# A change to a kernel

A Trainium2 kernel in Tile. Each change is traced through the code before it is run; then its result is given, and at the end why.

## The inputs

From the reference program:

~~~python
D_MODEL = 2048
BATCH = 1
SEQ = 256
DEPTH = 2
GRID_W = 64
CTX_LEN = 256
EPS = 1e-6
NA_HEADS = 8
NA_HEAD_DIM = 128
WIN_R = 8
WIN_C = 16
MLA_HEADS = 8
MLA_Q_RANK = 512
MLA_KV_RANK = 512
MLA_NOPE_DIM = 128
MLA_ROPE_DIM = 64
MLA_V_DIM = 128
MLA_SCALE = (MLA_NOPE_DIM + MLA_ROPE_DIM) ** -0.5
Q_BLOCK = 128
ROPE_BASE = 10000.0
DN_QK_HEADS = 16
DN_V_HEADS = 32
DN_K_DIM = 128
DN_V_DIM = 128
CONV_K = 5
CHUNK = 64
NA_WIDTH = NA_HEADS * NA_HEAD_DIM
MLA_WIDTH = MLA_HEADS * MLA_V_DIM
AB_MIX_WIDTH = NA_WIDTH + MLA_WIDTH
AB_SPLITS = (NA_WIDTH, NA_WIDTH, NA_WIDTH, MLA_Q_RANK, MLA_KV_RANK, MLA_ROPE_DIM, AB_MIX_WIDTH)
AB_IN_WIDTH = sum(AB_SPLITS)
DN_QK_WIDTH = DN_QK_HEADS * DN_K_DIM
DN_MIX_WIDTH = DN_V_HEADS * DN_V_DIM
DN_CONV_WIDTH = 2 * DN_QK_WIDTH + DN_MIX_WIDTH
DN_SPLITS = (DN_CONV_WIDTH, DN_MIX_WIDTH, 2 * DN_V_HEADS, 2 * DN_V_HEADS)
DN_IN_WIDTH = sum(DN_SPLITS)
F32 = jnp.float32
kernel_name = 'hybrid_na_mla_gdn_prefix_trunk'
def setup_inputs(seed: int = 0) -> dict:
    key = jax.random.key(seed)
    ks = iter(jax.random.split(key, 32))
    nrm = lambda shape, scale: jax.random.normal(next(ks), shape, F32) * scale
    ne, no = (DEPTH + 1) // 2, DEPTH // 2
    d = D_MODEL
    dt = jnp.exp(jax.random.uniform(next(ks), (no, 2, DN_V_HEADS), F32, minval=float(np.log(1e-3)), maxval=float(np.log(1e-1))))
    return {
        'x': nrm((BATCH, SEQ, d), 1.0),
        'c': nrm((BATCH, d), 1.0),
        'ctx': nrm((BATCH, CTX_LEN, d), 1.0),
        'c_ctx': nrm((d,), 1.0),
        'ab_w_mod': nrm((ne, d, 3 * d), d ** -0.5),
        'ab_b_mod': nrm((ne, 3 * d), 0.02),
        'ab_norm': 1.0 + nrm((ne, d), 0.1),
        'ab_w_in': nrm((ne, d, AB_IN_WIDTH), d ** -0.5),
        'ab_rpb': nrm((ne, NA_HEADS, 2 * WIN_R - 1, 2 * WIN_C - 1), 0.5),
        'ab_q_norm': 1.0 + nrm((ne, MLA_Q_RANK), 0.1),
        'ab_w_qb': nrm((ne, MLA_Q_RANK, MLA_HEADS * (MLA_NOPE_DIM + MLA_ROPE_DIM)), MLA_Q_RANK ** -0.5),
        'ab_kv_norm': 1.0 + nrm((ne, MLA_KV_RANK), 0.1),
        'ab_w_kvb': nrm((ne, MLA_KV_RANK, MLA_HEADS * (MLA_NOPE_DIM + MLA_V_DIM)), MLA_KV_RANK ** -0.5),
        'ab_w_out': nrm((ne, AB_MIX_WIDTH, d), AB_MIX_WIDTH ** -0.5),
        'dn_w_mod': nrm((no, d, 3 * d), d ** -0.5),
        'dn_b_mod': nrm((no, 3 * d), 0.02),
        'dn_norm': 1.0 + nrm((no, d), 0.1),
        'dn_w_in': nrm((no, d, DN_IN_WIDTH), d ** -0.5),
        'dn_conv': nrm((no, CONV_K, DN_CONV_WIDTH), CONV_K ** -0.5),
        'dn_a_log': jnp.log(jax.random.uniform(next(ks), (no, 2, DN_V_HEADS), F32, minval=1.0, maxval=16.0)),
        'dn_dt_bias': dt + jnp.log(-jnp.expm1(-dt)),
        'dn_o_norm': 1.0 + nrm((no, DN_V_DIM), 0.1),
        'dn_w_out': nrm((no, DN_MIX_WIDTH, d), DN_MIX_WIDTH ** -0.5),
        'final_norm': 1.0 + nrm((d,), 0.1),
    }
def setup_inputs(seed=0):
    import zlib
    import numpy as np
    out = dict(_drawn_inputs(seed))
    spreads = {}
    factors = {'ab_b_mod': 3.918,
     'ab_q_norm': 8.0,
     'ab_kv_norm': 4.017,
     'ab_rpb': 3.858,
     'dn_b_mod': 4.105}
    for name, (base, spread) in spreads.items():
        noise = np.random.default_rng([zlib.crc32(name.encode()), seed]).standard_normal(out[name].shape)
        drawn = base * np.exp(spread * noise) if base else spread * noise
        out[name] = __import__('jax').numpy.asarray(drawn.astype(out[name].dtype))
    for name, factor in factors.items():
        out[name] = (out[name] * factor).astype(out[name].dtype)
    return out
~~~

## The kernel

This version passes the check below. Parts that the changes do not touch are left out, as marked.

~~~python
import math
from contextlib import ExitStack, nullcontext
import concourse.bass as bass
import concourse.tile as tile
from concourse import mybir
from concourse._compat import with_exitstack
F32 = mybir.dt.float32
F32R = mybir.dt.float32r
AF = mybir.ActivationFunctionType
ALU = mybir.AluOpType
AX = mybir.AxisListType
PSUM = bass.MemoryType.PSUM
D = 2048
KT = 16
S = 256
T = 512
EPS = 1e-6
NA_SCALE = 128 ** -0.5
MLA_SCALE = 192 ** -0.5
NEG = -1.0e30
@with_exitstack
def trunk_kernel(ctx: ExitStack, tc: tile.TileContext, g):
    nc = tc.nc
    V, A, PE, P = nc.vector, nc.scalar, nc.tensor, nc.gpsimd
    const = ctx.enter_context(tc.tile_pool(name="const", bufs=1))
    wp = ctx.enter_context(tc.tile_pool(name="wp", bufs=2))
    big = ctx.enter_context(tc.tile_pool(name="big", bufs=1))
    dram = ctx.enter_context(tc.tile_pool(name="dram", bufs=1, space=bass.MemoryType.DRAM))
    mmp = ctx.enter_context(tc.tile_pool(name="mmp", bufs=2, space=PSUM))
    def mm_tile():
        return mmp.tile([128, T], F32, name="mm", tag="mm")
    def scratch(name, shape):
        return dram.tile(shape, F32, name=name, tag=name)
    def cst(name, shape, src=None):
        t = const.tile(shape, F32, name=name, tag=name)
        if src is not None:
            nc.scalar.dma_start(t, src)
        return t
    cc = cst("cc", [128, KT, 2], g["cond"])
    ident = cst("ident", [128, 128], g["ident"])
    ones = cst("ones", [128, 128])
    V.memset(ones, 1.0)
    half = cst("half", [128, 4])
    V.memset(half, -0.5)
    root = cst("root", [128, 4])
    V.memset(root, 0.5)
    epsv = cst("epsv", [128, 4])
    V.memset(epsv, EPS)
    vecs = cst("vecs", [128, 16 * 3 + 8 + 48 * 2 + 1], g["vecs"])
    ab_gain, dn_gain, f_gain = vecs[:, 0:16], vecs[:, 16:32], vecs[:, 32:48]
    q_gain, kv_gain = vecs[:, 48:52], vecs[:, 52:56]
    ab_bmod, dn_bmod = vecs[:, 56:104], vecs[:, 104:152]
    o_gain = vecs[:, 152:153]
    mods = [cst(f"mod{l}", [128, 48, 2]) for l in range(2)]
    Am = [cst(f"Am{l}", [128, KT, 2]) for l in range(2)]
    def load_raw(src, n=1024):
        raw = wp.tile([128, 1024], F32, name="raw", tag="raw", bufs=4)
        nc.sync.dma_start(raw[:, :n], src)
        return raw
    def split(raw, m=1024):
        hi = wp.tile([128, 1024], F32R, name="whi", tag="whi", bufs=3)
        lo = wp.tile([128, 1024], F32R, name="wlo", tag="wlo", bufs=3)
        A.copy(hi[:, :m], raw[:, :m])
        V.tensor_tensor(lo[:, :m], raw[:, :m], hi[:, :m].bitcast(F32), op=ALU.subtract)
        return hi, lo
    def load_split(src, n=2048):
        return [split(load_raw(src[:, c:min(n, c + 1024)], min(1024, n - c)), min(1024, n - c))
                for c in range(0, n, 1024)]
    def dense(ps, w, off, kt, xh, xl, k0=0, sl=slice(0, T), first=True, last=True):
        for k in range(kt):
            c = off + k * 128
            wh, wl = w[c // 1024]
            c = slice(c % 1024, c % 1024 + 128)
            PE.matmul(ps, wh[:, c], xh[:, k0 + k, sl], start=first and k == 0, stop=False)
            PE.matmul(ps, wh[:, c], xl[:, k0 + k, sl], start=False, stop=False)
            end = PE.matmul(ps, wl[:, c], xh[:, k0 + k, sl], start=False, stop=last and k == kt - 1)
        return end.ins
    def dense2(ps, w, off, kt, x, k0=0, first=True, last=True):
        p2 = ps.rearrange("p (c s) -> p c s", c=2)
        for k in range(kt):
            c = off + k * 128
            wh, wl = w[c // 1024]
            c = slice(c % 1024, c % 1024 + 128)
            start, stop = first and k == 0, last and k == kt - 1
            if stop:
                PE.matmul(p2[:, 0], wl[:, c], x[:, 0, k0 + k], start=False, stop=False)
            PE.matmul(p2, wh[:, c], x[:, :, k0 + k], start=start, stop=stop)
            if not stop:
                PE.matmul(p2[:, 0], wl[:, c], x[:, 0, k0 + k], start=False, stop=False)
    def sliced(wsrc, units, k0, n, xh, xl, pst, first, last):
        m = 128 * n
        raw = wp.tile([128, 1024], F32, name="raw", tag="raw", bufs=4)
        for e in range(2):
            nc.sync.dma_start(raw[:, m * e:m * e + m], wsrc[units[e]][:, 128 * k0:128 * k0 + m])
        w = split(raw, 2 * m)
        for e in range(2):
            dense(pst[e], [w], m * e, n, xh, xl, k0=k0, first=first, last=last)
    mod_loads = []
    def adaln(l, ps, pm, tp, order, bufs=3, after=None):
        wm, bmod, gain = ((g["ab_wm"], ab_bmod, ab_gain), (g["dn_wm"], dn_bmod, dn_gain))[l]
        for f0, n in order:
            ch, m = f0 // 4, 128 * n
            pmod = ps.tile([128, 512], F32, name="pmod", tag=pm[0], bufs=1)
            for kg in range(4):
# ... lines 105 to 107 left out
                if half == 0:
                    raw = [tp.tile([128, 1024], F32, name="mraw", tag="mraw", bufs=bufs) for _ in range(4 * m // w)]
# ... lines 110 to 121 left out
            acc = tp.tile([128, 512], F32, name="macc", tag="mraw", bufs=bufs)
            V.tensor_copy(acc[:, :m], pmod[:, :m])
            pt = ps.tile([128, 4, 128], F32, name="pmt", tag=pm[1], bufs=1)
# ... lines 125 to 135 left out
    def adaln_lanes(l, ps, pm, tp, chunks, after=None):
        wm, bmod, gain = ((g["ab_wm"], ab_bmod, ab_gain), (g["dn_wm"], dn_bmod, dn_gain))[l]
        for ch in chunks:
            acc = tp.tile([128, 2, 512], F32, name="lacc", tag="lacc", bufs=1)
            for kg in range(4):
                for i in range(2):
                    raw = tp.tile([128, 2, 512], F32, name="mraw", tag="mraw", bufs=3)
# ... lines 143 to 154 left out
            pt = ps.tile([128, 4, 2], F32, name="pml", tag=pm, bufs=1)
            for j in range(4):
                for s in range(2):
                    PE.matmul(pt[:, j, s:s + 1], acc[:, s, j * 128:j * 128 + 128], ones[:, 0:1], start=True, stop=True)
            f = slice(4 * ch, 4 * ch + 4)
            md = mods[l][:, f]
            V.tensor_tensor(md, pt, bmod[:, f].unsqueeze(2).broadcast_to([128, 4, 2]), op=ALU.add)
            if 4 <= ch < 8:
                f = slice(4 * ch - 16, 4 * ch - 12)
                V.tensor_scalar(Am[l][:, f], md, 1.0, None, op0=ALU.add)
                V.tensor_tensor(Am[l][:, f], Am[l][:, f], gain[:, f].unsqueeze(2).broadcast_to([128, 4, 2]), op=ALU.mult)
            yield
    def steps(it, n=1000):
        for _ in range(n):
            if next(it, it) is it:
                break
    def rstd_bcast(squares, nb, dim, ps, tag, tp, sq_tag="sq"):
        ss = ps.tile([128, 4], F32, name="ss", tag=tag, bufs=1)
        for tb in range(nb):
            for i, t in enumerate(squares[tb]):
                PE.matmul(ss[:, tb:tb + 1], t, ones[:, 0:1], start=i == 0, stop=i == len(squares[tb]) - 1)
        ms = tp.tile([128, 4], F32, name="ms", tag="ms")
        V.tensor_scalar(ms[:, :nb], ss[:, :nb], 1.0 / dim, EPS, op0=ALU.mult, op1=ALU.add)
        rs = tp.tile([128, 4], F32, name="rs", tag="rs")
        P.tensor_tensor(rs[:, :nb], ms[:, :nb], half[:, :nb], op=ALU.pow)
        dg = tp.tile([128, 4, 128], F32, name="dg", tag=sq_tag)
        rb = ps.tile([128, 512], F32, name="rb", tag=tag, bufs=1)
# ... lines 182 to 184 left out
        return rb
    def blocks_of(*tiles, n=T):
        return [[t[:, c:c + 128] for t in tiles] for c in range(0, n, 128)]
    def add_squares(acc, srcs, first, tp, n=T, sq_tag="sq", last=False):
        sq = acc if first else tp.tile([128, T], F32, name="sq", tag=sq_tag)
        m = n // len(srcs)
        for i, x in enumerate(srcs):
            A.activation(sq[:, i * m:(i + 1) * m], x, AF.Square)
        if not first and not last:
            V.tensor_tensor(acc[:, :n], acc[:, :n], sq[:, :n], op=ALU.add)
        return sq
    def modulate(l, src, rb, hh, hl, tp, ks=range(KT)):
        for k in ks:
            h = tp.tile([128, T], F32, name="mh", tag="mh", bufs=3)
# ... lines 199 to 210 left out
    def parts_tile(name):
        return big.tile([128, 2, KT, T], F32R, name=name, tag="hx")
    hx = parts_tile("hx")
    hh, hl = hx[:, 0], hx[:, 1]
    x1d = scratch("x1d", [128, KT, S])
    wab = g["ab_w"]
    abx = tc.alloc_tile_pool(name="abx", bufs=1)
    cond = abx.tile([128, KT, 32], F32, name="cond", tag="cond")
    xA = abx.tile([128, KT, S], F32, name="xA", tag="xA")
    xB = abx.tile([128, KT, S], F32, name="xB", tag="xB")
    NS, NP, MB = 16, 4, 7
    TR = 2
    with tc.tile_pool(name="s0", bufs=2) as tp, tc.tile_pool(name="s0p", bufs=1, space=PSUM) as ps:
        V.memset(cond, 0.0)
        A.activation(cond[:, :, 0:2], cc, AF.Silu)
        xs = ((xA, g["xT"]), (xB, g["cT"]))
        for j in range(0, KT, 4):
            for x, src in xs:
                nc.sync.dma_start(x[:, j:j + 4], src[:, j:j + 4])
        xq = tp.tile([128, 6, 4, S], F32, name="xq", tag="zs", bufs=1)
        sums = [xq[:, 0], xq[:, 1]]
        for j in range(0, KT, 4):
            for i, (x, _) in enumerate(xs):
                sq = xq[:, i if j == 0 else 2 + (j // 2 + i) % 4]
                A.activation(sq, x[:, j:j + 4], AF.Square)
                if j > 0:
                    V.tensor_tensor(sums[i], sums[i], sq, op=ALU.add)
        for t in sums:
            V.tensor_tensor(t[:, 0:2], t[:, 0:2], t[:, 2:4], op=ALU.add)
            V.tensor_tensor(t[:, 0], t[:, 0], t[:, 1], op=ALU.add)
        rb = rstd_bcast([b for t in sums for b in blocks_of(t[:, 0], n=S)], 4, D, ps, "pz3", tp)
        rbs = tp.tile([128, T], F32, name="rbs", tag="rbs", bufs=1)
        V.tensor_copy(rbs, rb)
        pz = [ps.tile([128, T], F32, name=f"pz{i}", tag=f"pz{i}") for i in range(NP)]
        zs = tp.tile([128, NS - NP, T], F32, name="zs", tag="zs", bufs=1)
        GROUPS = [(0, 1), (1, 1), (2, 2),(4,2),(6,2), (8, 4), (12, 4)]
        def mods_of(j):
            k0, n = GROUPS[j]
            return adaln(0, ps, ("pmod", "aux"), tp, [(k0, n), (16 + k0, n)], bufs=MB)
        def modulate_of(j, r=rbs):
            k0, n = GROUPS[j]
            modulate(0, lambda k, s: (xA, xB)[s][:, k], r, hh, hl, tp, range(k0, k0 + n))
# ... lines 253 to 270 left out
        go = [abx.tile([128, KT, S], F32, name="goA", tag="xA"), abx.tile([128, KT, S], F32, name="goB", tag="xB")]
# ... lines 272 to 275 left out
    with tc.tile_pool(name="ab", bufs=2, reuse_waits="tile") as tp, \
            tc.tile_pool(name="abp", bufs=2, space=PSUM, reuse_waits="tile") as ps:
        u, last_mm = NS, None
        mr = tc.alloc_tile_pool(name="mr", bufs=2)
        def later(pool, parts, after=None):
            for l, chunks, lanes in parts:
                if lanes:
                    yield from adaln_lanes(l, ps, "pm", pool, chunks, after)
                else:
                    yield from adaln(l, ps, ("pm", "pm"), pool, [(4 * ch, 4) for ch in chunks], after=after)
        ahead, pace = later(mr, ((0, range(8, 12), 1), (1, (0, 1), 1))), 1
        def unit(xh, xl, src=None):
            nonlocal u, last_mm
            if src is None:
                src = wab[u]
                u += 1
            p = mm_tile()
            for c in range(0, 2048, 1024):
                last_mm = dense(p, load_split(src[:, c:c + 1024], 1024), 0, 8, xh, xl, k0=c // 128, first=c == 0, last=c > 0)
                steps(ahead, pace)
            return p
# ... lines 297 to 300 left out
        def parts(src, name, n=T, scale=1.0, pool=None, bufs=1):
            t = (pool or tp).tile([128, 2, n], F32R, name=name, tag=name, bufs=bufs)
            both(t[:, 0], t[:, 1], src, scale)
            return t
        def both(hi, lo, src, scale=1.0):
            if scale == 1.0:
                A.copy(hi, src)
                V.tensor_tensor(lo, src, hi.bitcast(F32), op=ALU.subtract)
            else:
                A.mul(hi, src, scale)
                V.scalar_tensor_tensor(lo, src, scale, hi.bitcast(F32), op0=ALU.mult, op1=ALU.subtract)
        def product(ps, a, b, first, last):
            for i, (x, y) in enumerate(((0, 0), (0, 1), (1, 0))):
                PE.matmul(ps, a(x), b(y), start=first and i == 0, stop=last and i == 2)
        def attend(qT, kT, vT, h, bias=None, rope=None):
            pv = ps.tile([128, 4, 128], F32, name="pv", tag="tr", bufs=TR)
            for b in range(4):
                PE.transpose(pv[:, b], vT[:, b * 128:(b + 1) * 128], ident)
            vt = parts(pv.rearrange("p b d -> p (b d)"), "vt")
            po = ps.tile([128, T], F32, name="po", tag="st", bufs=1)
            for s in range(2):
                nk = 4 if s == 0 else 2
                c0 = 0 if s == 0 else S
                N = nk * 128
                PT = tp.tile([128, 2, 4, S], F32R, name="PT", tag="PT", bufs=1)
                for qb in range(2):
                    q0 = s * S + qb * 128
                    sp = ps.tile([128, T], F32, name="sp", tag="sp")
                    product(sp[:, :N], lambda i: qT[:, i, q0:q0 + 128], lambda i: kT[:, i, c0:T], True, rope is None)
                    if rope is not None:
                        qr, kr = rope
                        product(sp[:, :N], lambda i: qr[i][:, q0:q0 + 128], lambda i: kr[i][:, c0:T], False, True)
                    if s == 0 and bias is not None:
                        V.tensor_tensor(sp[:, :S], sp[:, :S], bias[:, qb], op=ALU.add)
                    mx = tp.tile([128, 1], F32, name="mx", tag="mx")
                    V.tensor_reduce(mx, sp[:, :N], axis=AX.X, op=ALU.max, negate=True)
                    pr = tp.tile([128, T], F32, name="pr", tag="pr")
                    sm = tp.tile([128, 1], F32, name="sm", tag="sm")
                    A.activation(pr[:, :N], sp[:, :N], AF.Exp, bias=mx, accum_out=sm)
                    rc = tp.tile([128, 1], F32, name="rc", tag="rc")
                    V.reciprocal(rc, sm)
                    V.tensor_scalar(pr[:, :N], pr[:, :N], rc, None, op0=ALU.mult)
                    pt = ps.tile([128, 4, 128], F32, name="pt", tag="tr", bufs=TR)
                    for b in range(nk):
                        PE.transpose(pt[:, b], pr[:, b * 128:(b + 1) * 128], ident)
                    qs = slice(qb * 128, (qb + 1) * 128)
                    both(PT[:, 0, :nk, qs], PT[:, 1, :nk, qs], pt[:, :nk])
                for b in range(nk):
                    c = (b if s == 0 else 2 + b) * 128
                    product(po[:, s * S:(s + 1) * S], lambda i: vt[:, i, c:c + 128], lambda i: PT[:, i, b],
                            b == 0, b == nk - 1)
                V.tensor_tensor(go[s][:, h], po[:, s * S:(s + 1) * S], go[s][:, h], op=ALU.mult)
        def keep(p, name):
            t = tp.tile([128, T], F32, name=name, tag=name, bufs=1)
            A.copy(t, p)
            return t
        def na_head(h):
            bias = tp.tile([128, 2, S], F32, name="bias", tag="bias")
            nc.sync.dma_start(bias, g["rpb"][h])
            qT = parts(unit(hh, hl), "qT", scale=NA_SCALE)
            kT = parts(unit(hh, hl), "kT")
            vT = keep(unit(hh, hl), "vT")
            return qT, kT, vT, h, bias
        for h in range(7):
            attend(*na_head(h))
            steps(ahead, 0)
        steps(ahead)
        mr.release()
        cr = tc.alloc_tile_pool(name="cr", bufs=1, reuse_waits="tile")
        craw = cr.tile([128, 8, T], F32, name="craw", tag="craw")
        rbl = []
        rbl2 = tp.tile([128, 2, T], F32, name="rbl", tag="vt", bufs=1)
        for i in range(2):
            qacc = rbl2[:, i]
            for j in range(4 * i, 4 * i + 4):
                A.copy(craw[:, j], unit(hh, hl))
                sq = add_squares(qacc, (craw[:, j],), j == 4 * i, tp, last=j == 4 * i + 3)
            rb = rstd_bcast(blocks_of(qacc, sq), 4, 512, ps, "pm", tp)
            V.tensor_copy(qacc, rb)
            rbl.append(qacc)
        krp = unit(hh, hl)
        rt = tp.tile([128, 2 * S + 128], F32, name="ropet", tag="ropet", bufs=1)
        nc.scalar.dma_start(rt, g["ropet"])
        cosT, sinT, perm = rt[:, :S], rt[:, S:2 * S], rt[:, 2 * S:]
        def roped(p, scale, parts_of):
            out = tp.tile([128, T], F32, name="rope", tag="rope", bufs=1)
            if scale == 1.0:
                A.copy(out, p)
            else:
                A.mul(out, p, scale)
            pp = ps.tile([128, S], F32, name="pp", tag="tr", bufs=TR)
            PE.matmul(pp, perm, out[:, :S], start=True, stop=True)
            t = tp.tile([128, S], F32, name="rtmp", tag="mtmp")
            V.tensor_tensor(t, pp, sinT, op=ALU.mult)
            V.tensor_tensor(out[:, :S], out[:, :S], cosT, op=ALU.mult)
            V.tensor_tensor(out[:, :S], out[:, :S], t, op=ALU.add)
            for r, hi, lo in parts_of:
                both(hi, lo, out[r])
        kr = tp.tile([128, 2, T], F32R, name="kr", tag="kr", bufs=1)
        roped(krp, 1.0, [(slice(0, 128), kr[:, 0], kr[:, 1])])
        na7 = na_head(7)
        cx = parts_tile("cx")
        ch, qr = cx[:, 0], cx[:, 1]
        for i, gain in enumerate((q_gain, kv_gain)):
            for k in range(4):
                j = 4 * i + k
                V.scalar_tensor_tensor(craw[:, j], craw[:, j], gain[:, k:k + 1], rbl[i], op0=ALU.mult, op1=ALU.mult)
                A.copy(ch[:, j], craw[:, j])
                V.tensor_tensor(ch[:, 8 + j], craw[:, j], ch[:, j].bitcast(F32), op=ALU.subtract)
        cr.release()
        mr = tc.alloc_tile_pool(name="mr2", bufs=2, reuse_waits="tile")
        ahead = later(mr, ((1, (2, 3, 8), 0),))
        rows = slice(0, 64), slice(64, 128)
        attend(*na7)
        w = load_split(g["ab_wqr"])
        for j in range(4):
            p = mm_tile()
            dense(p, w, j * 512, 4, ch, ch[:, 8:])
            for e in range(2):
                A.activation(qr[rows[1 - e], 4 * j + 2 * e:4 * j + 2 * e + 2],
                             ones[rows[1 - e], 0:1].unsqueeze(2).broadcast_to([64, 2, T]), AF.Copy, scale=0.0)
            roped(p, MLA_SCALE, [(rows[e], *[qr[rows[e], 4 * j + 2 * e + i] for i in range(2)]) for e in range(2)])
        for h in range(8):
            w = load_split(g["ab_wb"][h], 1536)
            o = []
            for j, (k0, name, sc) in enumerate(((0, "qT", MLA_SCALE), (4, "kT", 1.0), (4, "vT", 1.0))):
                p = mm_tile()
                last_mm = dense(p, w, j * 512, 4, ch, ch[:, 8:], k0)
                o.append(keep(p, name) if name == "vT" else parts(p, name, scale=sc))
            steps(ahead, 1)
            attend(*o, 8 + h, None, ([qr[:, 2 * h + i] for i in range(2)], [kr[:, i] for i in range(2)]))
        steps(ahead)
        steps(later(mr, ((1, (9,), 0),), last_mm))
        pace = 0
        gx = parts_tile("gx")
        gh, gl = gx[:, 0], gx[:, 1]
        for k in range(KT):
            for s in range(2):
                sl = slice(s * S, (s + 1) * S)
                A.copy(gh[:, k, sl], go[s][:, k])
                V.tensor_tensor(gl[:, k, sl], go[s][:, k], gh[:, k, sl].bitcast(F32), op=ALU.subtract)
        x1 = [abx.tile([128, KT, S], F32, name="x1A", tag="xA"), abx.tile([128, KT, S], F32, name="x1B", tag="xB")]
        qacc = tp.tile([128, T], F32, name="qacc", tag="rope", bufs=1)
        for j in range(KT):
            xr = tp.tile([128, T], F32, name="xr", tag="pr")
# ... lines 446 to 458 left out
        ahead = later(mr, ((1, (10, 11), 0),), last_mm)
# ... lines 460 to 466 left out
    dnp = ctx.enter_context(tc.tile_pool(name="dnp", bufs=1, reuse_waits="tile"))
    def dcst(name, shape, src=None):
        t = dnp.tile(shape, F32, name=name, tag=name)
        if src is not None:
            nc.sync.dma_start(t, src)
        return t
    side = dnp.tile([128, 3, 64], F32R, name="side", tag="side")
    idr = dnp.tile([128, 128], F32R, name="idr", tag="idr")
# ... lines 475 to 479 left out
    DW = g["dn_w"]
    U_BA, U_K, U_Q, U_Z, U_V = 0, 1, 17, 33, 65
# ... lines 482 to 487 left out
    def dunit(u, sl):
        w = load_split(DW[u])
        p = mm_tile()
        n = sl.stop - sl.start
        dense(p[:, :n], w, 0, KT, hh, hl, sl=sl)
        return p[:, :n]
    turn = {}
    def alt(name, shape):
        turn[name] = 1 - turn.get(name, 1)
        return vp.tile(shape, F32, name=name, tag=f"{name}{turn[name]}", bufs=1)
    def conv_begin(p, ch, out, x):
        x = x[:, :p.shape[-1]]
        A.copy(x, p)
        A.activation(out, p, AF.Copy, scale=taps[:, ch, 2:3])
        return x
    def conv_taps(x, ch, out, which):
        p3 = x.rearrange("p (s t) -> p s t", t=S)
        o3 = out.rearrange("p (s t) -> p s t", t=S)
        for t in which:
            d = t - 2
            i0, i1 = max(0, -d), S - max(0, d)
            V.scalar_tensor_tensor(o3[:, :, i0:i1], p3[:, :, i0 + d:i1 + d], taps[:, ch, t:t + 1], o3[:, :, i0:i1],
                                   op0=ALU.mult, op1=ALU.add)
    def pair(t):
        return slice(0, 4, 3) if t == 0 else slice(1, 3)
    def tile_act(dst, src, func, halves):
        for st in range(dst.shape[-1] // 128):
            d, c = dst[:, st * 128:(st + 1) * 128], src[:, st // 2 * S:st // 2 * S + S]
            if halves:
                A.activation(d.rearrange("p (b h i) -> p b h i", b=2, h=2),
                             c.rearrange("p (c b i) -> p b c i", c=4, b=2)[:, :, pair(st % 2)], func)
            else:
                A.activation(d.rearrange("p (h i) -> p h i", h=2),
                             c.rearrange("p (c i) -> p c i", c=4)[:, pair(st % 2)], func)
    def by_pair(dst, src):
        A.copy(dst.rearrange("p s (h b i) -> p s b h i", h=2, b=2), src.rearrange("p s (b h i) -> p s b h i", b=2, h=2))
    def by_chunk(dst, src):
        for b in range(2):
            for h in range(2):
                nc.sync.dma_start(dst[64 * h + 32 * b:64 * h + 32 * b + 32], src[quad(b, h)])
    def quad(b, h):
        q = 2 * b + h
        return slice(32 * q, 32 * q + 32)
    FULL, XS = slice(0, T), slice(0, S)
    vp = ctx.enter_context(tc.tile_pool(name="vp", bufs=2, reuse_waits="tile"))
    def conv_silu(u, sl, ch, halves):
        return conv_of(dunit(u, sl), ch, halves)
    def conv_of(p, ch, halves):
        n = p.shape[-1]
        acc = vp.tile([128, T], F32, name="acc", tag="acc")[:, :n]
        conv_taps(conv_begin(p, ch, acc, alt("cin", [128, T])), ch, acc, (1, 3, 0, 4))
        ac2 = alt("ac2", [128, T])[:, :n]
        tile_act(ac2, acc, AF.Silu, halves)
        return ac2
    v_of, x_of, xp_of = {}, {}, {}
    def project(u, p):
        for i in range(p.shape[-1] // 128):
            x = x_of[u].rearrange("p (c i) -> p c i", c=4)[:, pair(i % 2)]
            V.scalar_tensor_tensor(x, p[:, i * 128:i * 128 + 128].rearrange("p (h i) -> p h i", h=2),
                                   mods[1][:, 32 + u, 0:1], x, op0=ALU.mult, op1=ALU.add)
    with tc.tile_pool(name="dn", bufs=2, reuse_waits="tile") as tp, \
            tc.tile_pool(name="dnps", bufs=2, space=PSUM, reuse_waits="tile") as ps:
        gst = tp.tile([128, 2, 16, 4, 2], F32, name="gst", tag="QKm", bufs=1)
        km = tp.tile([128, 1024], F32, name="km", tag="kq0", bufs=1)
        bst = km[:, 0:256].rearrange("p (u a k s h) -> p u a k s h", u=8, a=2, k=2, s=4)
        kinv, knorm = [km[:, c:c + 64].rearrange("p (k s) -> p k s", s=4) for c in (256, 320)]
        vnorm = tp.tile([128, 16, 4], F32, name="vnorm", tag="vnorm", bufs=1)
        qeps = tp.tile([128, 16, 2], F32, name="qeps", tag="qeps", bufs=1)
        cons = tp.tile([128, 1792], F32, name="cons", tag="sp", bufs=1)[:, :1600]
        nc.sync.dma_start(cons, g["dnc"])
        ch = cons[:, 0:768].rearrange("p (a n) -> p a n", a=6)
# ... lines 559 to 562 left out
        bg = vp.tile([128, T], F32, name="bg", tag="acc")
        t1 = vp.tile([128, T], F32, name="t1", tag="acc")
        t2 = tp.tile([128, T], F32, name="t2", tag="rhs")
        nea = tp.tile([128, 1], F32, name="nea", tag="nea", bufs=1)
        hi = slice(64, 128)
        A.activation(bg[:64], p[:64], AF.Sigmoid)
        A.activation(t1[hi], p[hi], AF.Identity, bias=ad[hi, 1:2])
        A.activation(t2[hi], t1[hi], AF.Abs)
        A.activation(t2[hi], t2[hi], AF.Exp, scale=-1.0)
        A.activation(t2[hi], t2[hi], AF.Ln, bias=1.0)
        V.scalar_tensor_tensor(t1[hi], t1[hi], 0.0, t2[hi], op0=ALU.max, op1=ALU.add)
        A.activation(nea[hi], ad[hi, 0:1], AF.Exp)
        V.tensor_scalar(bg[hi], t1[hi], nea[hi], -1.0, op0=ALU.mult, op1=ALU.mult)
        pb = ps.tile([128, 4, 128], F32, name="pb", tag="ks")
        bgp = alt("ac2", [128, T])
        tile_act(bgp, bg, AF.Copy, True)
        for st in range(4):
# ... lines 580 to 586 left out
        pgt = ps.tile([128, 2, 128], F32, name="pgt", tag="ks")
        for d in range(2):
            PE.matmul(pgt[:, d], gfl[:, d], cum[:, d], start=True, stop=True)
        gts = tp.tile([128, 2, 2, 128], F32R, name="gts", tag="X", bufs=1)
        gcol = [tp.tile([128, 8, 64], F32R, name=f"gcol{d}", tag="rhs") for d in range(2)]
        grow = [tp.tile([128, 2, 128], F32R, name=f"grow{d}", tag=f"ghl{d}", bufs=1) for d in range(2)]
# ... lines 593 to 599 left out
        def load_sums(kh):
            for d in range(2):
                src = sums[d][8 * kh:8 * kh + 8]
                for h in range(2):
                    nc.sync.dma_start(grow[d][32:48, kh % 2].bitcast(F32).rearrange("r (b h i) -> r h b i", b=2, h=2)[:, h],
                                      src.rearrange("u (x h b i) -> (u x) h b i", x=2, h=2, b=2)[:, h])
                nc.sync.dma_start(gcol[d][0:4].bitcast(F32), src.rearrange("u (r i) -> r u i", r=4))
        for d in range(2):
            pg = ps.tile([128, 4, 128], F32, name="pg", tag="ks")
# ... lines 609 to 618 left out
        def head(kh):
            sg, k2 = kh // 2, kh % 2
            nrm = tp.tile([128, 4], F32, name="nrm", tag="nrm")
# ... lines 622 to 626 left out
            pt = ps.tile([128, 4, 128], F32, name="ptk", tag="ks")
            for st in range(4):
                PE.transpose(pt[:, st], ack[:, st * 128:(st + 1) * 128], ident)
            junk = tp.tile([128, 128], F32, name="junk", tag="qtok", bufs=1)
# ... lines 631 to 636 left out
            ss = ps.tile([128, 2], F32, name="qss", tag="tr", bufs=1)
# ... lines 638 to 640 left out
            sp = tp.tile([128, 1792], F32, name="sp", tag="sp", bufs=1)
            kq = sp[:, 0:768].rearrange("p (s t) -> p s t", s=6)
            ktok = sp[:, 768:1280].rearrange("p (s t) -> p s t", s=4)
            AT = sp[:, 1280:1792].rearrange("p (a t h i) -> p a t h i", a=2, t=2, h=2)
# ... lines 645 to 652 left out
            for d, c, n in ((0, 0, 4), (1, 2, 4), (1, 1, 2)):
                pd = ps.tile([128, 512], F32, name="pd", tag="xu")[:, :128 * n].rearrange("p (u i) -> p u i", i=64)
                PE.matmul(pd, idr, side[:, c].unsqueeze(1).broadcast_to([128, 2 * n, 64]), start=True, stop=False)
                PE.matmul(pd, grow[d][:, kh % 2], gcol[d][:, :2 * n], start=False, stop=True)
                DTs.append(tp.tile([128, n, 2, 64], F32, name="DT", tag="DT") if n == 4 else
                           tp.tile([128, n, 2, 64], F32, name="DTo", tag="DTo", bufs=1))
                A.activation(DTs[-1].rearrange("p s h i -> p (s h) i"), pd, AF.Exp, scale=-1.0 if c == 2 else 1.0)
            yield
            if k2 == 0:
                NTs[sg] = tp.tile([128, 2, 2, 4, 2, 64], F32, name="NT", tag=f"NT{sg % 3}", bufs=1)
            kk = ps.tile([128, 4, 128], F32, name="kk", tag="kk", bufs=1)
# ... lines 664 to 679 left out
        def inverse(sg):
            NTu = NTs[sg].rearrange("p a k s h i -> p (a k s h) i")
            U = tp.tile([128, 2, 32, 64], F32, name="U", tag="U", bufs=1)
            X = tp.tile([128, 32, 32], F32, name="X", tag="X", bufs=1)
            L = tp.tile([128, 32, 32], F32, name="L", tag="L", bufs=1)
# ... lines 685 to 691 left out
            bt = tp.tile([128, 2, 8, 2], F32, name="bt", tag="bt", bufs=1)
# ... lines 693 to 695 left out
            bv = tp.tile([128, 32], F32, name="bv", tag="bv", bufs=1)
# ... lines 697 to 699 left out
            for k in range(31):
                rows, cols = slice(k + 1, 32), slice(0, k + 1)
                n, m = 31 - k, k + 1
                o = tp.tile([128, 16 * 16], F32, name="outer", tag="outer")[:, :n * m].rearrange("p (n m) -> p n m", n=n)
# ... lines 704 to 713 left out
            def left(d):
                px = ps.tile([128, 16, 32], F32, name="px", tag="xu")
                for u in range(16):
                    for h in range(2):
                        r1, r2 = quad(0, h), quad(1, h)
                        PE.matmul(px[r2, u], NTu[r1, 16 * d + u, hi], U[r1, 1, 16 * d + u, lo], start=True, stop=True,
                                  tile_position=(r1.start, r2.start))
                Xs = tp.tile([128, 16, 32], F32, name="Xs", tag="Xs")
                A.mul(Xs[64:128], px[64:128], -1.0)
                return Xs
# ... lines 724 to 727 left out
            pu = [ps.tile([128, 16, 32], F32, name="pu", tag="xu") for _ in range(2)]
# ... lines 729 to 746 left out
        ZH = 13
        def zunits(kh):
            zt = tp.tile([128, 2, S], F32, name="zt", tag="zt", bufs=1)
            for j in range(2):
                tile_act(zt[:, j], dunit(U_Z + 2 * kh + j, XS), AF.Silu, False)
                yield
            nc.sync.dma_start(spz[kh], zt)
        def mix(main, filler, n):
            for i, _ in enumerate(main):
                if i % n == n - 1:
                    next(filler, None)
        def chain(*parts):
            for p in parts:
                yield from p
# ... lines 761 to 774 left out
        def v_tiles(kh):
            if kh < 3:
                room[kh] = V_AT(kh)
            vx = room[kh % 3]
            vc = tp.tile([128, 512], F32, name="vc", tag="rhs")
            v_of[kh] = [t.rearrange("p (t e v) -> p t e v", t=2, e=2) for t in (vx, vc)]
            return v_of[kh]
        def v_store(kh, j, pv):
            for st, t in enumerate(v_of[kh]):
                for i in range(2):
                    A.activation(t[:, i, j], pv[:, 2 * st + i], AF.Copy, scale=vnorm[:, kh, 2 * st + i:2 * st + i + 1])
        def values(kh):
            v_tiles(kh)
            for j in range(2):
                ac2 = conv_silu(U_V + 2 * kh + j, FULL, 32 + 2 * kh + j, False)
                pv = ps.tile([128, 4, 128], F32, name="pvv", tag="tr", bufs=1)
                for st in range(4):
                    PE.transpose(pv[:, st], ac2[:, st * 128:(st + 1) * 128], ident)
                v_store(kh, j, pv)
                yield
        def V_AT(k):
            if k == 2:
                return tp.tile([128, 512], F32, name="vx2", tag="zt", bufs=1)
            if k == 0:
                room["a"] = tp.tile([128, 2048], F32, name="ra", tag="NT2", bufs=1)
            return room["a"][:, 512 * k:512 * k + 512]
        room = {}
        heads = woven()
        for _ in range(6):
# ... lines 804 to 820 left out
        FS = [(0, 0), (1, 0), (1, 1), (0, 1)]
        class Head:
            pass
        def cut(t, i, shape):
            n = math.prod(shape)
            v = t[:, i * n:i * n + n]
            return v.rearrange("p (a b c) -> p a b c", a=shape[0], b=shape[1]) if len(shape) == 3 else \
                v.rearrange("p (a b) -> p a b", a=shape[0])
        def pair_of(at, shape):
            return [cut(room[t], i, shape) for t, i in at]
        for n, tag, size in (("b", "NT0", 2048), ("c", "NT1", 2048), ("e", "U", 4096), ("f", "sp", 1792), ("g", "kq0", 1024),
                             ("h", "DTo", 256)):
            room[n] = tp.tile([128, size], F32, name="r" + n, tag=tag, bufs=1)
        B, Q = [2, 4, 128], [2, 2, 128]
# ... lines 835 to 838 left out
        kq = [pair_of((("g", 0), ("g", 1)), [4, 128]),
              [tp.tile([128, 2, 128], F32, name="kq1", tag=t, bufs=1) for t in ("QKm", "qtok")]]
        kt = [pair_of((("f", 4), ("f", 5)), [2, 128]),
              [tp.tile([128, 2, 128], F32, name="kt1", tag=t, bufs=1) for t in ("ghl0", "ghl1")]]
# ... lines 843 to 845 left out
        Rs = vp.tile([128, T], F32, name="R", tag="cin1", bufs=1)
        Rs = [cut(Rs, i, [2, 128]) for i in range(2)]
        vh = vp.tile([128, T], F32R, name="vh", tag="ac21", bufs=1)
        vss = [[cut(vh, i, [2, 128]), tp.tile([128, 2, 128], F32R, name="vl", tag="outer")] for i in range(2)]
        tail_e = room["e"][:, 3072:].rearrange("p (a b) -> p a b", a=4)
        ksp = tp.tile([128, 2, 2, 2, 128], F32R, name="ksp", tag="X", bufs=1)
        vns = pair_of((("f", 6), ("h", 0)), [2, 128])
        def blocks(dst, src):
            nc.sync.dma_start(dst[0:64, :, :, 0:64], src[0:64])
            for a in range(2):
                nc.sync.dma_start(dst[64:128, a, :, 64:128], src[64:128, 1 - a])
        def load(kh, s):
            o = Head()
            o.s, o.kh = s, kh
            n = 4 if s == 0 else 2
            o.kq, o.kt = kq[s][kh % 2], kt[s][kh % 2]
            nc.sync.dma_start(o.kq, spk[kh][:, 512 * s:512 * s + 128 * n].rearrange("p (s t) -> p s t", t=128))
            nc.sync.dma_start(o.kt, spt[kh][:, 256 * s:256 * s + 256].rearrange("p (s t) -> p s t", t=128))
            u0 = (kh % 2) * 8 + s * 4
            o.ub = zb[s][kh % 2]
            blocks(o.ub, spu[kh // 2][:, :, u0:u0 + 4])
            if s == 0:
                o.ab = zb[2][kh % 2]
                blocks(o.ab, spt[kh][:, 512:1024].rearrange("p (a u i) -> p a u i", a=2, i=64))
                o.ot = ots[kh % 2]
            return o
        def split_keys(o):
            h, l = ksp[:, o.s, 0], ksp[:, o.s, 1]
            A.copy(h, o.kt)
            P.tensor_tensor(l, o.kt, h.bitcast(F32), op=ALU.subtract)
        def step(o, n):
# ... lines 877 to 881 left out
            R = o.v[:, t]
            if n == 0:
                split_keys(o)
            pks = ps.tile([128, 4, 128], F32, name="pks", tag=("xu", "kk")[s], bufs=2 - s)
            if not first:
# ... lines 887 to 891 left out
                R = Rs[s]
# ... lines 893 to 899 left out
            ptr = ps.tile([128, 4, 128], F32, name="ptr", tag="ks")
# ... lines 901 to 914 left out
            if not last:
                p0 = pks[:, 2:4] if s == 1 else ps.tile([128, 2, 128], F32, name="psu", tag="xu")
# ... lines 917 to 940 left out
        ngain = tp.tile([128, 1], F32, name="ngain", tag="ngain", bufs=1)
        V.tensor_scalar(ngain, o_gain, -1.0, None, op0=ALU.mult)
        def finish(o):
            ot = o.ot
            nrm = tp.tile([128, 4], F32, name="nrm", tag="nrm")
            rn = tp.tile([128, 4], F32, name="rn", tag="rn")
# ... lines 947 to 959 left out
            po = ps.tile([128, 2, 2, 128], F32, name="pot", tag="tr", bufs=1)
# ... lines 961 to 968 left out
        NE = 8
        W = [DW[u][:, c:c + 1024] for u in range(U_V + 2, U_V + 32) for c in (0, 1024)]
        NV = len(W)
        wo_order = [(u, c) for u in range(NE) for c in range(3)]
        W += [g["dn_wo"][u][:, 1024 * c:1024 * c + 1024] for u, c in wo_order]
        raws, wt = [], []
        def hi():
            j = len(wt)
            if j < len(W):
                while len(raws) < min(len(W), j + 3):
                    raws.append(load_raw(W[len(raws)]))
                h = wp.tile([128, 1024], F32R, name="whi", tag="whi", bufs=3)
                A.copy(h, raws[j])
                wt.append([h])
        def lo():
            j = len(wt) - 1
            if len(wt[j]) == 1:
                h = wt[j][0]
                w = wp.tile([128, 1024], F32R, name="wlo", tag="wlo", bufs=3)
                V.tensor_tensor(w, raws[j], h.bitcast(F32), op=ALU.subtract)
                wt[j].append(w)
        def tile_mm(p, j, k0, xh, xl, sl, first, last):
            for k in range(8):
                if sl is XS:
                    dense2(p, [tuple(wt[j])], 128 * k, 1, gx, k0=k0 + k, first=first and k == 0, last=last and k == 7)
                    yield
                    continue
                dense(p, [tuple(wt[j])], 128 * k, 1, xh, xl, k0=k0 + k, sl=sl, first=first and k == 0, last=last and k == 7)
                yield
        class Unit:
            pass
        def nothing():
            return iter(())
        vq = []
        def value_unit(q):
            o = Unit()
            o.kh, o.j = 1 + q // 2, q % 2
            o.ch = 32 + 2 * o.kh + o.j
            o.p = mm_tile()
            if o.j == 0:
                v_tiles(o.kh)
            return o
        def take(it, n):
            for _ in range(n):
                if next(it, it) is it:
                    return
# ... lines 1015 to 1017 left out
        def gate(k, n, go=None):
            if go is None:
                go = (tp.tile([128, 4, S], F32, name="gin", tag="L", bufs=1) if k // 4 % 2 else tail_e)[:, :n]
                nc.sync.dma_start(go, god[:, k:k + n])
            A.copy(gh[:, k:k + n], go)
            P.tensor_tensor(gl[:, k:k + n], go, gh[:, k:k + n].bitcast(F32), op=ALU.subtract)
        def residual(u, p):
            if u % 2 == 0:
                xo = vp.tile([128, 2, S], F32, name="xo", tag=("acc", "acc", "ac20", "cin0")[u // 2], bufs=(2, 2, 1, 1)[u // 2])
                nc.sync.dma_start(xo, x1d[:, u:u + 2])
                xp_of[u // 2] = xo
                for e in range(2):
                    x_of[u + e] = xo[:, e]
            project(u, p)
        def early():
            done = None
            for i, (u, c) in enumerate(wo_order):
                if c == 0:
                    p = mm_tile()
                for k, _ in enumerate(tile_mm(p, NV + i, 8 * c, gh, gl, XS, c == 0, c == 2)):
                    if done and k == 4:
                        residual(*done)
                        done = None
                    yield
                if c == 2:
                    done = u, p
            residual(*done)
        cs, xs, fins = {}, {}, {}
        cs[0] = load(0, 1)
        order = tc.manual_schedule(engines={mybir.EngineType.PE, mybir.EngineType.DVE, mybir.EngineType.Activation})
        order.__enter__()
# ... lines 1049 to 1051 left out
        GATES = {56: (0, 4, 8), 57: (12, 16), 58: (20,), 66: (24,)}
        LAG = 6
        fins = nothing()
        for st in range(-2, 64 + LAG):
            i, n = st // 4, st % 4
            j, m = (st - LAG) // 4, (st - LAG) % 4
            if n == 0 and i < 16:
                cs[i].v = v_of[i][1]
                cs[i].St = tp.tile([128, 2, 2, 128], F32, name="St", tag=("DT", "DT", "Xs")[i % 3])
                if i < 15:
                    cs[i + 1] = load(i + 1, 1)
            if m == 0:
                if -1 <= j < 15:
                    xs[j + 1] = load(j + 1, 0)
                    xs[j + 1].v, xs[j + 1].St = v_of[j + 1][0], cs[j + 1].St
                if j >= 0:
# ... lines 1068 to 1071 left out
            X = step(xs[j], m) if j >= 0 else nothing()
            C = step(cs[i], n) if 0 <= i < 16 else nothing()
# ... lines 1074 to 1082 left out
            if prev is not None and st % 2 == 0:
                acc = vp.tile([128, T], F32, name="acc", tag="acc")
                x = conv_begin(prev.p, prev.ch, acc, vp.tile([128, T], F32, name="cin", tag="cin0", bufs=1))
            elif prev is not None:
                ac2 = vp.tile([128, T], F32, name="ac2", tag="ac20", bufs=1)
# ... lines 1088 to 1102 left out
            if prev is not None and st % 2 == 1:
                pv = ps.tile([128, 4, 128], F32, name="pvv", tag="tr", bufs=1)
# ... lines 1105 to 1117 left out
            take(X, 1)
            if x is not None and prev is not None and st % 2 == 0:
                conv_taps(x, prev.ch, acc, (0, 4))
            if m == 2:
                take(fins, 1)
            if vals and st % 2 == 1:
                prev = cur
            for k in GATES.get(st, ()):
# ... lines 1126 to 1134 left out
        xo = tp.tile([128, KT - NE, S], F32, name="xr", tag="NT2", bufs=1)
        nc.sync.dma_start(xo, x1d[:, NE:])
        for u in range(NE, KT):
            x_of[u] = xo[:, u - NE]
            xp_of[u // 2] = xo[:, u // 2 * 2 - NE:u // 2 * 2 - NE + 2]
        qacc = tp.tile([128, T], F32, name="qacc", tag="DT")
        i = 0
        for u in [v for e in range(KT - NE) for v in (e, NE + e)]:
            k0 = 24 if u < NE else 0
            w = load_split(g["dn_wo"][u][:, 128 * k0:], 4096 - 128 * k0)
            p = mm_tile() if i % 2 else ps.tile([128, T], F32, name="mm2", tag="ks")
# ... lines 1146 to 1159 left out
def _layout(inputs):
# ... lines 1161 to 1163 left out
    def fm(a):
        return np.ascontiguousarray(a.T.reshape(-1, 128, a.shape[0]).transpose(1, 0, 2))
    def units(w, kt=None):
        K, C = w.shape
        return np.ascontiguousarray(w.reshape(K // 128, 128, C // 128, 128).transpose(2, 1, 0, 3)).reshape(C // 128, 128, K)
    def vec(v):
        return v.reshape(-1, 128).T
    r["xT"], r["cT"] = fm(f("x")[0]), fm(f("ctx")[0])
    cond = np.empty((128, KT, 2), np.float32)
# ... lines 1173 to 1238 left out
def _program(arrays):
    import concourse.bacc as _bacc
    import concourse.tile as _tile
    nc = _bacc.Bacc("TRN2", target_bir_lowering=False, num_devices=1)
    g = {n: nc.dram_tensor(n, a.shape, F32, kind="ExternalInput").ap() for n, a in arrays.items()}
    g["out"] = nc.dram_tensor("out", (128, KT, S), F32, kind="ExternalOutput").ap()
    with _tile.TileContext(nc, schedule_with_timeline_sim=True) as tc:
        trunk_kernel(tc, g)
    return nc
def kernel(**inputs):
    import numpy as np
    from concourse.bass_utils import run_bass_kernel_spmd as _run
    arrays = _layout(inputs)
    nc = _program(arrays)
    r = _run(nc, [arrays], core_ids=[0])
    o = np.asarray(r.results[0]["out"])
    return np.ascontiguousarray(o.transpose(2, 1, 0)).reshape(1, S, D)
~~~

## The check

Each version is built for the chip and then run in the instruction-level simulator with its race detector on. The run must end, and the outputs must be finite and agree with the reference within bounds. A version can fail by a data race, a semaphore race, a deadlock, NaN or inf, wrong values, a read of memory that it has not written, or a refusal by the build. The simulator fills memory that was never written with NaN and refuses most reads of bytes that still belong to an earlier tile. Tile gives a tile its slot at its first write; tiles of one tag take their slots in the order in which the code first writes them, while other ready work may be reordered; a deadlock over slots is found when the kernel is built.

## Change 1, to the kernel above

~~~diff
--- before.py
+++ after.py
@@ -52,6 +52,7 @@
     ab_bmod, dn_bmod = vecs[:, 56:104], vecs[:, 104:152]
     o_gain = vecs[:, 152:153]
     mods = [cst(f"mod{l}", [128, 48, 2]) for l in range(2)]
+    cond1 = cst("cond1", [128, KT, 1])
     Am = [cst(f"Am{l}", [128, KT, 2]) for l in range(2)]
     def load_raw(src, n=1024):
         raw = wp.tile([128, 1024], F32, name="raw", tag="raw", bufs=4)
@@ -164,6 +165,32 @@
                 V.tensor_scalar(Am[l][:, f], md, 1.0, None, op0=ALU.add)
                 V.tensor_tensor(Am[l][:, f], Am[l][:, f], gain[:, f].unsqueeze(2).broadcast_to([128, 4, 2]), op=ALU.mult)
             yield
+    def lanes(l, chunks, acc_of, cnd, n, pt_of):
+        wm, bmod = ((g["ab_wm"], ab_bmod), (g["dn_wm"], dn_bmod))[l]
+        tiles = [(ch, t) for ch in chunks for t in range(8)]
+        load = lambda ch, t: load_raw(wm[ch, t // 2][:, t % 2 * 1024:t % 2 * 1024 + 1024])
+        ahead = load(*tiles[0])
+        yield
+        for i, (ch, t) in enumerate(tiles):
+            raw, ahead = ahead, load(*tiles[i + 1]) if i + 1 < len(tiles) else None
+            if t == 0:
+                acc = acc_of(ch)
+            for q in range(2):
+                k = 2 * t + q
+                for e in range(n):
+                    x = raw[:, 512 * q:512 * q + 512]
+                    if k == 0:
+                        V.tensor_scalar(acc[e], x, cnd[:, k, e:e + 1], None, op0=ALU.mult)
+                    else:
+                        V.scalar_tensor_tensor(acc[e], x, cnd[:, k, e:e + 1], acc[e], op0=ALU.mult, op1=ALU.add)
+            yield
+            if t == 7:
+                pt = pt_of(n)
+                for j in range(4):
+                    for e in range(n):
+                        PE.matmul(pt[:, j, e:e + 1], acc[e][:, j * 128:j * 128 + 128], ones[:, 0:1], start=True, stop=True)
+                f = slice(4 * ch, 4 * ch + 4)
+                V.tensor_tensor(mods[l][:, f, :n], pt, bmod[:, f].unsqueeze(2).broadcast_to([128, 4, n]), op=ALU.add)
     def steps(it, n=1000):
         for _ in range(n):
             if next(it, it) is it:
@@ -223,6 +250,7 @@
     with tc.tile_pool(name="s0", bufs=2) as tp, tc.tile_pool(name="s0p", bufs=1, space=PSUM) as ps:
         V.memset(cond, 0.0)
         A.activation(cond[:, :, 0:2], cc, AF.Silu)
+        A.copy(cond1, cond[:, :, 0:1])
         xs = ((xA, g["xT"]), (xB, g["cT"]))
         for j in range(0, KT, 4):
             for x, src in xs:
@@ -367,6 +395,8 @@
         steps(ahead)
         mr.release()
         cr = tc.alloc_tile_pool(name="cr", bufs=1, reuse_waits="tile")
+        ahead = lanes(1, (2, 3), lambda ch: [tp.tile([128, T], F32, name="lacc", tag="bias") for _ in range(2)], cond, 2,
+                      lambda n: ps.tile([128, 4, n], F32, name="pml", tag="pm", bufs=1))
         craw = cr.tile([128, 8, T], F32, name="craw", tag="craw")
         rbl = []
         rbl2 = tp.tile([128, 2, T], F32, name="rbl", tag="vt", bufs=1)
@@ -398,6 +428,7 @@
                 both(hi, lo, out[r])
         kr = tp.tile([128, 2, T], F32R, name="kr", tag="kr", bufs=1)
         roped(krp, 1.0, [(slice(0, 128), kr[:, 0], kr[:, 1])])
+        steps(ahead)
         na7 = na_head(7)
         cx = parts_tile("cx")
         ch, qr = cx[:, 0], cx[:, 1]
@@ -409,7 +440,7 @@
                 V.tensor_tensor(ch[:, 8 + j], craw[:, j], ch[:, j].bitcast(F32), op=ALU.subtract)
         cr.release()
         mr = tc.alloc_tile_pool(name="mr2", bufs=2, reuse_waits="tile")
-        ahead = later(mr, ((1, (2, 3, 8), 0),))
+        ahead = iter(())
         rows = slice(0, 64), slice(64, 128)
         attend(*na7)
         w = load_split(g["ab_wqr"])
@@ -430,7 +461,6 @@
             steps(ahead, 1)
             attend(*o, 8 + h, None, ([qr[:, 2 * h + i] for i in range(2)], [kr[:, i] for i in range(2)]))
         steps(ahead)
-        steps(later(mr, ((1, (9,), 0),), last_mm))
         pace = 0
         gx = parts_tile("gx")
         gh, gl = gx[:, 0], gx[:, 1]
@@ -972,10 +1002,11 @@
         wo_order = [(u, c) for u in range(NE) for c in range(3)]
         W += [g["dn_wo"][u][:, 1024 * c:1024 * c + 1024] for u, c in wo_order]
         raws, wt = [], []
+        depth = 3
         def hi():
             j = len(wt)
             if j < len(W):
-                while len(raws) < min(len(W), j + 3):
+                while len(raws) < min(len(W), j + depth):
                     raws.append(load_raw(W[len(raws)]))
                 h = wp.tile([128, 1024], F32R, name="whi", tag="whi", bufs=3)
                 A.copy(h, raws[j])
@@ -1051,6 +1082,8 @@
         outs = early()
         GATES = {56: (0, 4, 8), 57: (12, 16), 58: (20,), 66: (24,)}
         LAG = 6
+        gates = lanes(1, (8, 9), lambda ch: [room["e"][:, 3072 + 512 * (ch % 2):3584 + 512 * (ch % 2)]], cond1, 1,
+                      lambda n: ps.tile([128, 4, n], F32, name="pml", tag="tr", bufs=1))
         fins = nothing()
         for st in range(-2, 64 + LAG):
             i, n = st // 4, st % 4
@@ -1122,6 +1155,10 @@
                 take(fins, 1)
             if vals and st % 2 == 1:
                 prev = cur
+            if st == 3:
+                depth = 2
+            if 4 <= st < 56:
+                depth = 2 if next(gates, 0) is None else 3
             for k in GATES.get(st, ()):
                 gate(k, 4)
             if st == 68:
~~~

### Trace

1. The hunks, in order.
 - `cond1 = cst("cond1", [128, KT, 1])`: new const tile, 64 bytes per partition.
 - New generator `lanes`: takes `raw` slots from `wp` (4 buffers), accumulates on VectorE, reduces over partitions with PE into a caller's PSUM tile, writes `mods[l][:, f, :n]`.
 - `A.copy(cond1, cond[:, :, 0:1])` after the Silu.
 - `ahead = lanes(1, (2, 3), ...)` after `mr.release()`: `tp` tag "bias", PSUM tag "pm".
 - `steps(ahead)` before `na_head(7)`.
 - `later(mr, ((1, (2, 3, 8), 0),))` becomes `iter(())`; the chunk 9 call is removed.
 - `depth` replaces the constant 3 in `hi`.
 - `gates = lanes(1, (8, 9), ...)`: `room["e"]` columns 3072 to 4095, PSUM tag "tr", `cond1`.
 - One `gates` step per `st` from 4 to 55, with `depth` toggled.

2. Is the arithmetic the same product? Tile t covers `wm[ch, t // 2]` columns `t % 2 * 1024` onward, and k = 2t + q. For t=0, k is 0 and 1; for t=5, group 2, second half, k is 10 and 11; for t=7, group 3, k is 14 and 15. `adaln_lanes` likewise has four `kg`, two `i`, and a [128, 2, 512] tile. The k=0 trip initialises with `tensor_scalar`, and the other 15 accumulate. The matmul of `acc[e][:, j*128:...]` against `ones[:, 0:1]` sums over partitions and puts output column j*128+p on partition p, as `adaln_lanes` does. The layout lines of `wm` are left out (parts of `adaln`, `_layout`); the printed shapes agree.

3. Do chunks 2, 3, 8, 9 need the `Am` update that `lanes` lacks? The printed condition is `if 4 <= ch < 8`, so none of these four does. Their remaining job is `mods` plus bias, which the last line of `lanes` writes.

4. Chunks 8 and 9 now write only column 0 of `mods[1][:, 32:40]`. Who reads column 1? The printed reader is `project`: `mods[1][:, 32 + u, 0:1]`. No printed line reads column 1 for these f. `cond1` holds column 0 of `cond`, which is the matching lane.

5. `cond` and `cond1` sources. `A.activation(cond[:, :, 0:2], cc, AF.Silu)` precedes the copy. `cond` lives in `abx` and is read by `lanes(1, (2, 3))` during the `ab` phase, where printed code still allocates from `abx`. `cond1` is in `const`, so it survives into the `dn` phase.

6. Trip count of the first `lanes`. Each `unit` calls `steps(ahead, pace)` twice with `pace` 1. Eight units for `craw` and one for `krp` give 18 calls. Call 1 loads tile 0; calls 2 to 9 do chunk 2; call 10 does chunk 2's matmuls and then chunk 3's t=0; call 17 ends chunk 3's t=7; call 18 does its matmuls and exhausts the generator. `steps(ahead)` then is empty. `unit` reads `ahead` from the enclosing function, and `lanes` has its own local `ahead`, so the names do not mix.

7. Tag "bias", two buffers. At call 2, `acc_of(2)` takes two tiles of 512 floats; the biases of heads 0 to 6 have had their last read in `attend`. At call 10, chunk 2's matmuls are coded before `acc_of(3)`. `bias` of head 7 comes after `steps(ahead)`, so all four `lacc` tiles have their last readers earlier in code. No slot wait points forward.

8. Tag "pm", one buffer, shared with `rstd_bcast(..., "pm", tp)`. That call runs without a generator step inside it, and `V.tensor_copy(qacc, rb)` follows at once. The `pml` tiles fall at call 10 (fifth unit, after the first `rstd_bcast` and its copy) and call 18 (inside `krp`). Each `pml` is read immediately by the `tensor_tensor`. The lifetimes are disjoint. Each matmul has `start=True` on its own column; the Trainium skill's PSUM page says that clears bits and not data, and nothing accumulates across these columns.

9. Raw slots in the `ab` phase: `lanes` holds one prefetched tile, and at a step briefly two. `load_split` inside `unit` codes its split right after the load. At most three are live, against four.

10. Removal of the chunks 2, 3, 8 and 9 calls: does anything lose a wait? Tile derives waits from accesses. `mr2` stays allocated and is still used by `later(mr, ((1, (10, 11), 0),), last_mm)`. `steps(iter(()), 1)` gets its own iterator back as default and breaks.

11. `gates` trip by trip. st=4: load tile 0. st=5 to 12: chunk 8, t=0 to 7. st=13: matmuls of chunk 8, then chunk 9 t=0. st=20: t=7. st=21: matmuls, the generator ends, `next(gates, 0)` returns 0 and `depth` becomes 3. Later trips return 0 as well. The first possible `residual` consumer follows work on `gh`, filled by `GATES` at st=56 and beyond, so `mods[1]` f 32 to 39 are written first.

12. Can the raw slots jam under the manual order of PE, DVE and Activation? A load must not need a release coded after its own first read on the same pinned engine. With `depth` 2, after `hi` for j, tiles j and j+1 are live until `lo`. A `gates` step adds the current tile and the next: at most 2 + 2 = 4. At st=3 and before, `hi` may have loaded j, j+1, j+2; `depth = 2` takes effect at st=4, where `hi` for j+1 finds `len(raws)` already j+3 and loads nothing, so live are at most j+1, j+2 and the first gate tile. Even three value tiles plus that one make four. With `depth` 3 only three value tiles are live and no gate tile remains after st=21. `hi` always has raws[j], since j+2 exceeds j. The count fits four slots.

13. `room["e"]` columns 3072 to 4095: chunk 8 uses 3072:3584, chunk 9 uses 3584:4096. The printed other user is `tail_e`, filled by `gate` from st=56. Chunk 9's last read is at st=21. Lines 835 to 838 and 843 to 845, which cut room tiles, are left out; the definition of `tail_e` as its own quarter fits with their stopping at 3072.

14. Tag "tr", one buffer in `dn`. Is a `pot` or `pvv` still open when `pml` is coded at st=13 and st=21? Both are odd. `pvv` is allocated earlier in the same trip, so any `pot` open from before would already have blocked it. The rest of `pvv`'s readers lie in lines 1105 to 1117, left out, but `v_store` elsewhere follows the transposes directly. At these trips m is 7 % 4 = 3 and 15 % 4 = 3, so the printed `take(fins, 1)` for m == 2 does not run. What `finish` holds open inside those unseen lines is not visible; no printed line leaves "tr" open.

15. Operand legality. `scalar_tensor_tensor` reads SBUF `x`, a [128, 1] scalar and SBUF `acc`, all starting at partition 0, so the quadrant hazard the Trainium skill describes for VectorE is absent. The last `tensor_tensor` has one PSUM input and one SBUF input. With n=1 the broadcast is [128, 4, 1], matching `pt` and `mods[1][:, f, :1]`. Exact in-place overlap of `acc` is elementwise. The added space is 64 bytes in `const`; other storage reuses existing tags.

16. Weighing. No printed line yields a fault. The riskiest new accesses are `pml` on tag "tr" amid `finish`, and the shared raw slots; the first is closed by `pvv` being taken earlier in the same odd trip, the second by the count staying within four. The forecast is that the version passes, with residual doubt from the unseen `finish` and room cuts.

Verdict before the run: it passes the check (chance of passing: 82 in 100).

### Result

The version passed the check.

## Why change 1 passed

A near version deadlocked:

~~~text
DeadlockException: Deadlock detected!
Tile xr_23671 (needed by I-23672, InstDMACopy from kernel.py::1171) is waiting for a slot of tag 'NT2' of pool 'dn' (bufs=1); all of that tag's slots are held by ra_16503.
Tile pvv_19133 (needed by I-19134, InstMatmult from kernel.py::1139) is waiting for a slot of tag 'tr' of pool 'dnps' (bufs=1); all of that tag's slots are held by pml_19080.
Tile raw_19404 (needed by I-19405, InstDMACopy from kernel.py::59) is waiting for a slot of tag 'raw' (without tag= or offset=, a tile's tag is its name) of pool 'wp' (bufs=4); all of that tag's slots are held by raw_19005, raw_19104, raw_19205, raw_19302.
[cut]
~~~

From that version to this one:

~~~diff
--- before.py
+++ after.py
@@ -190,5 +190,4 @@
                     for e in range(n):
                         PE.matmul(pt[:, j, e:e + 1], acc[e][:, j * 128:j * 128 + 128], ones[:, 0:1], start=True, stop=True)
-                yield
                 f = slice(4 * ch, 4 * ch + 4)
                 V.tensor_tensor(mods[l][:, f, :n], pt, bmod[:, f].unsqueeze(2).broadcast_to([128, 4, n]), op=ALU.add)
@@ -1004,8 +1003,9 @@
         W += [g["dn_wo"][u][:, 1024 * c:1024 * c + 1024] for u, c in wo_order]
         raws, wt = [], []
+        depth = 3
         def hi():
             j = len(wt)
             if j < len(W):
-                while len(raws) < min(len(W), j + 3):
+                while len(raws) < min(len(W), j + depth):
                     raws.append(load_raw(W[len(raws)]))
                 h = wp.tile([128, 1024], F32R, name="whi", tag="whi", bufs=3)
@@ -1156,6 +1156,8 @@
             if vals and st % 2 == 1:
                 prev = cur
+            if st == 3:
+                depth = 2
             if 4 <= st < 56:
-                next(gates, None)
+                depth = 2 if next(gates, 0) is None else 3
             for k in GATES.get(st, ()):
                 gate(k, 4)
~~~

It holds because `lanes` codes the `pml` matmuls and their reader, `V.tensor_tensor(mods[l][:, f, :n], pt, ...)`, with no `yield` between them. Tag "tr" has one slot, shared with `pvv`, so `pml` must have its last reader coded before the next `pvv` is written. PE, DVE and Activation are under `manual_schedule`.

The near version had a `yield` there. Counting one step per `st` from 4: chunk 8's `pml` comes at st=13 and is read at st=14, where no `pvv` is coded, since that needs `st % 2 == 1`. The extra yield shifts chunk 9: t=0 at st=14, t=7 at st=21, `pml` at st=22, reader at st=23. There the `pvv` transposes precede the `gates` step. PE stops at them, and the read that would free the slot is on DVE, likely behind work needing later PE results; those lines are partly left out.

The message names this pair: `pvv_19133` waits for "tr", held by `pml_19080`. The `raw_19404` and `xr_23671` waits are likely consequences: by this count no gate load remains, so the four held `raw` tiles are likely weight prefetches. The deciding rule is that the tag's one slot (`bufs=1` in the message) is held until its tile's last reader, which under `manual_schedule` must not stand on its engine behind work that needs the next tile of that tag. Without the yield, reader and matmuls share the trips st=13 and st=21.

On a chip. No chip run of this version is shown, and a pass in the simulator leaves that open.

The trace in hindsight. Step 8 had the deciding fact, "Each `pml` is read immediately by the `tensor_tensor`", but only for tag "pm". Step 14 looked for `pot` or `pvv` left open, not for `pml` left open across a `yield`.

Step 16 says the "tr" use is "closed by `pvv` being taken earlier in the same odd trip". The trip order is true, but it does not close the risk: an unread `pml` would still meet the next `pvv`. The adjacent reader closes it. 

Steps 13 and 14 rested partly on left-out room cuts and `finish`, and step 12 on unseen `hi` and `lo` call sites. The pass settles those doubts for the check; whether the raw-slot count of four was needed is not run by itself.

To carry over. When a generator interleaved into a manually ordered loop takes a one-slot PSUM tag, count its steps against the other user's trips, and check that no `yield` lies between the tile's first write and its last reader when that user comes next.
